# A change to a kernel

A Trainium2 kernel in raw Bass. Each change is traced through the code before it is run; then its result is given, and at the end why.

## The inputs

From the reference program:

~~~python
D_MODEL = 2048
BATCH = 1
SEQ = 128
DEPTH = 1
DEC_BATCH = 1
DEC_SEQ = 256
PAST_LEN = 128
GRID_W = 64
D_MIX = D_MODEL
D_A = D_MIX // 2
D_B = D_MIX - D_A
HEAD_A = 64
H_A = D_A // HEAD_A
CHUNK = 128
H_B = 8
HEAD_B = D_B // H_B
LORA_W = 64
LORA_A = 64
N_SHIFT = 4 * D_A + 2 * LORA_W + 2 * LORA_A
P_IN = N_SHIFT + 2 * D_B
PK_HEADS = 8
D_KEY = 256
HALF_KEY = D_KEY // 2
N_KEYS = 128
N_EXPERTS = N_KEYS * N_KEYS
TOPK = 16
TOKEN_BLOCK = 128
EPS = 1e-6
GN_EPS = 64e-5
kernel_name = "hybrid_rwkv7_chunkgmlp_peer_diffusion_step"
F32 = jnp.float32
_drawn_inputs = setup_inputs
def setup_inputs(seed: int = 0) -> dict:
    key = jax.random.key(seed)
    ks = jax.random.split(key, 40)
    nrm = lambda i, shape, s: jax.random.normal(ks[i], shape, F32) * s
    D = D_MODEL
    return {
        'x_prompt': nrm(0, (BATCH, SEQ, D), 1.0),
        'x_sample': nrm(1, (DEC_BATCH, DEC_SEQ, D), 1.0),
        'c': nrm(2, (DEC_BATCH, D), 1.0),
        'state_fwd': nrm(3, (DEC_BATCH, DEPTH, H_A, HEAD_A, HEAD_A), 0.5),
        'state_bwd': nrm(4, (DEC_BATCH, DEPTH, H_A, HEAD_A, HEAD_A), 0.5),
        'c_ctx': nrm(5, (D,), 1.0),
        'w_ada': nrm(6, (DEPTH, D, 6 * D), 0.5 * D ** -0.5),
        'b_ada': nrm(7, (DEPTH, 6 * D), 0.02),
        'g_pre1': 1.0 + nrm(8, (DEPTH, D), 0.02),
        'g_post1': 1.0 + nrm(9, (DEPTH, D), 0.02),
        'g_pre2': 1.0 + nrm(10, (DEPTH, D), 0.02),
        'g_post2': 1.0 + nrm(11, (DEPTH, D), 0.02),
        'w_in': nrm(12, (DEPTH, D, P_IN), D ** -0.5),
        'mu_shift': jax.random.uniform(ks[13], (DEPTH, N_SHIFT), F32),
        'w0': nrm(14, (DEPTH, 2, D_A), 0.5),
        'w2': nrm(15, (DEPTH, 2, LORA_W, D_A), 0.1),
        'a0': nrm(16, (DEPTH, 2, D_A), 0.3),
        'a2': nrm(17, (DEPTH, 2, LORA_A, D_A), 0.5 * LORA_A ** -0.5),
        'k_k': 0.85 + nrm(18, (DEPTH, D_A), 0.05),
        'k_a': 1.0 + nrm(19, (DEPTH, D_A), 0.05),
        'r_k': nrm(20, (DEPTH, H_A, HEAD_A), 0.1),
        'ln_x_w': 1.0 + nrm(21, (DEPTH, D_A), 0.02),
        'ln_x_b': nrm(22, (DEPTH, D_A), 0.02),
        'ln_v_w': 1.0 + nrm(23, (DEPTH, D_B), 0.02),
        'ln_v_b': nrm(24, (DEPTH, D_B), 0.02),
        'w_s': nrm(25, (DEPTH, H_B, CHUNK, CHUNK), CHUNK ** -0.5),
        'b_s': 1.0 + nrm(26, (DEPTH, H_B, CHUNK), 0.02),
        'w_out': nrm(27, (DEPTH, D_MIX, D), D_MIX ** -0.5),
        'w_query': nrm(28, (DEPTH, D, PK_HEADS * D_KEY), D ** -0.5),
        'sub_keys': nrm(29, (DEPTH, 2, PK_HEADS, N_KEYS, HALF_KEY), HALF_KEY ** -0.5),
        'expert_u': nrm(30, (DEPTH, N_EXPERTS, D), D ** -0.5),
        'expert_v': nrm(31, (DEPTH, N_EXPERTS, D), D ** -0.5),
    }
def setup_inputs(seed=0):
    import zlib
    import numpy as np
    out = dict(_drawn_inputs(seed))
    spreads = {}
    factors = {'state_fwd': 4.32,
     'state_bwd': 3.625,
     'g_post2': 8.0,
     'ln_x_w': 3.137,
     'ln_x_b': 3.403,
     'ln_v_w': 3.161,
     'ln_v_b': 3.412,
     'b_s': 3.206}
    for name, (base, spread) in spreads.items():
        noise = np.random.default_rng([zlib.crc32(name.encode()), seed]).standard_normal(out[name].shape)
        drawn = base * np.exp(spread * noise) if base else spread * noise
        out[name] = jnp.asarray(drawn.astype(out[name].dtype))
    for name, factor in factors.items():
        out[name] = (out[name] * factor).astype(out[name].dtype)
    return out
~~~

## The kernel

This version passes the check below. Parts that the changes do not touch are left out, as marked.

~~~python
from contextlib import ExitStack
import numpy as np
import concourse.bass as bass
from concourse import mybir
F32 = mybir.dt.float32
F32R = mybir.dt.float32r
U32 = mybir.dt.uint32
I32 = mybir.dt.int32
ALU = mybir.AluOpType
ACT = mybir.ActivationFunctionType
AX = mybir.AxisListType
P = 128
D = 2048
KD = D // P
CTX, LAT = 128, 256
T = CTX + LAT
TILES = T // P
GRID_W = 64
GRID_H = LAT // GRID_W
# ... lines 20 to 22 left out
PAIRS = DA // P
# ... lines 24 to 27 left out
TOPK = 16
# ... lines 29 to 71 left out
class Tally:
    def __init__(self, sem, start=0):
        self.sem, self.v = sem, start
# ... lines 75 to 84 left out
    def wait(self, n=None):
# ... lines 86 to 107 left out
def build_program(nc, x_t, c_t, cols_in, tables_in, spread_in, w_ada, w_in, w2a2, w_s, b_s, state_t, w_out, w_query,
                  keys_t, expert_u, expert_v, u_rows, y_out, state_out):
    ctx = ExitStack()
    def sem(name, start=0):
        return Tally(ctx.enter_context(nc.semaphore(name)), start)
    def sb(stack, name, shape, dt=F32):
        return stack.enter_context(nc.sbuf_tensor(name, shape, dt))
    with ctx:
        ps = ctx.enter_context(nc.psum_tensor("ps", [P, 8, 512], F32))
# ... lines 117 to 119 left out
        mod = sb(ctx, "mod", [P, 96, 2])
# ... lines 121 to 151 left out
        class Stream:
# ... lines 153 to 170 left out
            def high(self, act, it, n):
# ... lines 172 to 176 left out
                nc.scalar.activation(self.parts[n % len(self.parts)][0], self.raw[u], ACT.Copy).then_inc(hi_ready.sem, 1)
# ... lines 178 to 203 left out
            def two_drains(self, eng, parts, split, drains):
                first, both = parts[0] // RING, (parts[0] + parts[1]) // RING
                for start, end, drain in ((0, first, drains[0]), (first, both - 1, drains[1])):
                    with eng.Fori(start, end) as it:
# ... lines 208 to 231 left out
        def ada_block(pe, c, w, bank, at, first=True, last=True):
# ... lines 233 to 237 left out
        def finish_modulation(ch, a, b, sums):
            ch.link(nc.vector.tensor_tensor(
                mod[:, a:b, :], sums,
                col("b_ada", a, b - a).rearrange("p (j o) -> p j o", o=1).to_broadcast([P, b - a, 2]), ALU.add))
            for first, gain, scales in ((16, "g_pre1", True), (32, "g_post1", False), (64, "g_pre2", True), (80, "g_post2", False)):
                if a <= first < b:
                    m = mod[:, first:first + 16, :]
                    g = col(gain, 0, 16).rearrange("p (j o) -> p j o", o=1).to_broadcast([P, 16, 2])
                    if scales:
                        ch.done(nc.vector.scalar_tensor_tensor(out=m, in0=m, scalar=1.0, in1=g, op0=ALU.add, op1=ALU.mult))
# ... lines 248 to 250 left out
        class Modulate:
# ... lines 252 to 255 left out
            def vector(self, dve):
# ... lines 257 to 261 left out
                def context(k):
                    dve.wait_ge(dve_to_act.sem, dve_to_act.v + k + 1)
                    nc.vector.tensor_scalar(dst[:, k, 0:CTX], dst[:, k, 0:CTX], mod[:, self.scale_at + k, 0:1],
                                            mod[:, self.shift_at + k, 0:1], ALU.mult, ALU.add).then_inc(ctx_modulated.sem, 1)
# ... lines 266 to 274 left out
            def scalar(self, act):
                dst = self.dst
                ch = Chain(act, act_chain)
                for k in range(KD):
                    act.wait_ge(dve_to_act.sem, dve_to_act.v + k + 1)
                    ch.done(nc.scalar.activation(dst[:, k, CTX:T], dst[:, k, CTX:T], ACT.Identity,
                                                 bias=mod[:, self.shift_at + k, 1:2], scale=mod[:, self.scale_at + k, 1:2]))
                    ch.wait()
                    act.wait_ge(ctx_modulated.sem, ctx_modulated.v + k + 1)
                    nc.scalar.activation(hhi[:, k, :], dst[:, k, :], ACT.Copy).then_inc(act_to_dve.sem, 1)
# ... lines 285 to 289 left out
        with ExitStack() as s_scope, nc.Block() as block:
            row = sb(s_scope, "row", [P, RING, CTX + 2])
            grid = sb(s_scope, "grid", [P, RING, GRID_H + 2, GRID_W + 2])
            near = sb(s_scope, "near", [P, T])
            near2 = sb(s_scope, "near2", [P, LAT])
# ... lines 295 to 297 left out
            PART_ENDS = (5, 10, 14, KD)
            part_of = [sum(k >= end for end in PART_ENDS) for k in range(KD)]
# ... lines 300 to 307 left out
            n3 = near[:, CTX:T].rearrange("p (h w) -> p h w", w=GRID_W)
# ... lines 309 to 384 left out
            def _(act):
# ... lines 386 to 394 left out
                def modulate(k):
                    act.wait_ge(part_scaled.sem, part_of[k] + 1)
                    act.wait_ge(dve_to_act.sem, dve_to_act.v + k + 1)
                    ch.done(nc.scalar.activation(hf[:, k, CTX:T], hf[:, k, CTX:T], ACT.Identity,
                                                 bias=mod[:, k, 1:2], scale=mod[:, KD + k, 1:2]))
                    ch.wait()
                    act.wait_ge(ctx_modulated.sem, ctx_modulated.v + k + 1)
                    nc.scalar.activation(hhi[:, k, :], hf[:, k, :], ACT.Copy).then_inc(act_to_dve.sem, 1)
                for n in range(ADA_FRONT):
# ... lines 404 to 406 left out
                    nc.scalar.activation(ada_rows[:, n % 2, :], ps[:, 2 + n % 2, 0:P], ACT.Copy).then_inc(ada_out.sem, 1)
# ... lines 408 to 419 left out
                def drain_shift(it, u):
# ... lines 421 to 423 left out
                    nc.scalar.activation(z[:, bass.ds(j, 1), :].rearrange("p o t -> p (o t)"), ps[:, u, 0:T],
                                         ACT.Copy, scale=mu1[:, 0, bass.ds(j, 1)])
                    nc.scalar.activation(row[:, u, 1:CTX + 1], ps[:, u, 0:CTX], ACT.Copy)
                    nc.scalar.activation(grid[:, u, 1:GRID_H + 1, 1:GRID_W + 1],
                                         ps[:, u, CTX:T].rearrange("p (h w) -> p h w", w=GRID_W),
                                         ACT.Copy).then_inc(bank_free.sem, 1)
# ... lines 430 to 435 left out
            def _(dve):
# ... lines 437 to 446 left out
                ch.link(nc.vector.tensor_scalar(mu1[:, 0, :], col("mu", 0, NSHIFT), -1.0, 1.0, ALU.mult, ALU.add))
# ... lines 448 to 455 left out
                def finish(part):
                    a, end = part_of.index(part), PART_ENDS[part]
                    size = end - a
                    dve.wait_ge(ada_turned.sem, 2 * end)
                    for first in (a, KD + a):
                        m = mod[:, first:first + size, :]
                        ch.done(nc.vector.tensor_tensor(
                            m, ps[:, SUM_BANK[part], 2 * first:2 * (first + size)].rearrange("p (j s) -> p j s", s=2),
                            col("b_ada", first, size).rearrange("p (j o) -> p j o", o=1).to_broadcast([P, size, 2]), ALU.add))
                    ch.wait()
                    ch.link(nc.vector.scalar_tensor_tensor(
                        out=m, in0=m, scalar=1.0,
                        in1=col("g_pre1", a, size).rearrange("p (j o) -> p j o", o=1).to_broadcast([P, size, 2]),
                        op0=ALU.add, op1=ALU.mult))
# ... lines 470 to 474 left out
                for k in range(KD):
# ... lines 476 to 479 left out
                    nc.vector.tensor_scalar(hf[:, k, 0:CTX], hf[:, k, 0:CTX], mod[:, KD + k, 0:1],
                                            mod[:, k, 0:1], ALU.mult, ALU.add).then_inc(ctx_modulated.sem, 1)
# ... lines 482 to 487 left out
                def drain_shift(it, u):
# ... lines 489 to 494 left out
                    ch.done(nc.vector.tensor_tensor(near[:, 0:CTX], row[:, u, 0:CTX], row[:, u, 2:CTX + 2], ALU.add))
                    ch.done(nc.vector.tensor_tensor(n3, gr[:, 0:GRID_H, 1:GRID_W + 1], gr[:, 2:GRID_H + 2, 1:GRID_W + 1], ALU.add))
                    b = ch.done(nc.vector.tensor_tensor(g3, gr[:, 1:GRID_H + 1, 0:GRID_W], gr[:, 1:GRID_H + 1, 2:GRID_W + 2], ALU.add))
                    ch.wait(b)
                    ch.done(nc.vector.tensor_tensor(near[:, CTX:T], near[:, CTX:T], near2[:, :], ALU.add))
                    zc = z[:, bass.ds(j, 1), 0:CTX].rearrange("p o t -> p (o t)")
                    zl = z[:, bass.ds(j, 1), CTX:T].rearrange("p o t -> p (o t)")
                    nc.vector.scalar_tensor_tensor(out=zc, in0=near[:, 0:CTX], scalar=mu1[:, 1, bass.ds(j, 1)], in1=zc,
                                                   op0=ALU.mult, op1=ALU.add)
                    ch.wait()
                    nc.vector.scalar_tensor_tensor(out=zl, in0=near[:, CTX:T], scalar=mu1[:, 2, bass.ds(j, 1)], in1=zl,
                                                   op0=ALU.mult, op1=ALU.add).then_inc(shifted.sem, 1)
# ... lines 507 to 559 left out
        def front_factors(act, it, d):
# ... lines 561 to 563 left out
            for i, (src, sc) in enumerate(srcs):
                nc.scalar.activation(fac[d][i][:, :], src[:, :], ACT.Exp, scale=sc)
            factors.inc(nc.scalar.activation(half_next[d][:, :], tot[d][:, :], ACT.Exp, scale=-EXP_HALF))
        def front_step(dve, it, n):
            d = n // 4 if n < 8 else (n - 8) // 5
            fc = Chain(dve, front_chain, it, FRONT)
            if n < 8:
                k = n % 4
                fc.n = 7 * d + (0, 3, 4, 7)[k]
                if k == 0:
# ... lines 574 to 576 left out
                    for i in range(TILES):
                        c = slice(i * P, (i + 1) * P)
                        fc.done(nc.vector.tensor_tensor_scan(cum[:, c], table("ones"), sg[d][:, c], 0.0, ALU.mult, ALU.add))
# ... lines 580 to 590 left out
            else:
                k = (n - 8) % 5
                fc.n = 14 + 3 * d + k
                if k == 0:
                    gates.wait(dve, it, d + 3)
                    fc.done(nc.vector.tensor_scalar(kd[d][:, :], aa[d][:, :], colr("k_a", it), ka1[:, bass.ds(it, 1)], ALU.mult, ALU.add))
# ... lines 597 to 609 left out
        with ExitStack() as c_scope, nc.Block() as block:
# ... lines 611 to 618 left out
            squared, squares_sum, root_ready, inverse_ready = sem("squared"), sem("squares_sum"), sem("root_ready"), sem("inverse_ready")
# ... lines 620 to 622 left out
            tanh_done = Tally(tab_in.sem, 16)
# ... lines 624 to 633 left out
            def _(pe):
# ... lines 635 to 637 left out
                for j in range(PAIRS):
                    pe.wait_ge(squared.sem, j + 1)
                    last = pe.matmul(ps[0:16, 6, 0:T], table("heads16")[:, 16 * j:16 * j + 16], norm[:, j, :],
                                     start=(j == 0), stop=(j == PAIRS - 1))
                last.then_inc(squares_sum.sem, 1)
# ... lines 643 to 686 left out
            def _(act):
                nc.scalar.activation(z[:, Z_LW, :], z[:, Z_LW, :], ACT.Tanh).then_inc(tanh_done.sem, 1)
                for j in range(PAIRS):
                    nc.scalar.activation(norm[:, j, :], z[:, Z_K + j, :], ACT.Square, scale=col("k_k", j)).then_inc(squared.sem, 1)
# ... lines 691 to 693 left out
                act.wait_ge(squares_sum.sem, 1)
# ... lines 695 to 697 left out
                def affine(j):
# ... lines 699 to 701 left out
                    nc.scalar.activation(vn[:, j % RING, :], vz[:, j, :], ACT.Identity, bias=col("ln_v_b", j), scale=col("ln_v_w", j)
                                         ).then_inc(vn_ready.sem, 1)
                def copy(j):
# ... lines 705 to 707 left out
                    nc.scalar.activation(vt[:, j % RING, :], ps[:, 2 + j % RING, 0:T], ACT.Copy).then_inc(vt_ready.sem, 1)
# ... lines 709 to 719 left out
            def _(dve):
                ch = Chain(dve, dve_chain)
                ch.done(nc.vector.tensor_scalar(ka1[:, :], col("k_a", 0, PAIRS), -1.0, 1.0, ALU.mult, ALU.add))
# ... lines 723 to 732 left out
                def scale(j):
# ... lines 734 to 738 left out
                def add_bias(j):
                    dve.wait_ge(mixed.sem, j + 1)
                    nc.vector.tensor_tensor(biased[:, j % RING, :].rearrange("p (c t) -> p c t", c=TILES),
                                            ps[:, 4 + j % RING, 0:T].rearrange("p (c t) -> p c t", c=TILES),
                                            bsp[:, j:j + 1, :].to_broadcast([P, TILES, P]), ALU.add).then_inc(bias_added.sem, 1)
# ... lines 744 to 746 left out
                scale(0)
                scale(1)
# ... lines 749 to 752 left out
                for j in range(HB):
                    if j + 2 < HB:
                        scale(j + 2)
# ... lines 756 to 761 left out
            squared.v += PAIRS
            squares_sum.v += 1
# ... lines 764 to 773 left out
        with ExitStack() as d_scope, nc.Block() as block:
# ... lines 775 to 867 left out
            def _(pool):
# ... lines 869 to 874 left out
                for it in range(PAIRS):
                    v_copied.inc(nc.gpsimd.tensor_copy(vs[:, :], zb(Z_V, it)))
                    ch = Chain(pool, pool_chain, it, 2)
                    for g in range(2):
# ... lines 879 to 883 left out
                        init_ready.inc(nc.gpsimd.tensor_tensor(tt[:, g], tt[:, g], e, ALU.add))
# ... lines 885 to 891 left out
                    nc.gpsimd.tensor_scalar(zb(Z_K, it), zb(Z_K, it), colr("ln_x_b", it), None, ALU.add)
                ch.close(PAIRS)
            @block.scalar
            def _(act):
                def ada_copy(it, late):
                    act.wait_ge(ada_used.sem, ADA_FRONT + PER_PAIR * it + (PER_PAIR if late else ADA_EARLY))
                    act.wait_ge(ada_turned.sem, ADA_FRONT + 2 * it + late)
                    nc.scalar.activation(ada_row[:, :], ps[:, 7 if late else 3, 0:P], ACT.Copy).then_inc(ada_out.sem, 1)
                def ada_sums(it, late):
# ... lines 901 to 903 left out
                    nc.scalar.activation(mod[:, a:a + n, :], ps[:, bank, at:at + 2 * n].rearrange("p (j s) -> p j s", s=2),
                                         ACT.Copy).then_inc(ada_kept.sem, 1)
                def keep_factors(it):
                    for d in range(2):
                        toks.wait(act, it, 2 + d)
                        toks_ready.inc(nc.scalar.activation(btok[d][:, :, :, :].rearrange("p a b c -> p (a b c)"),
                                                            ps[:, 1 + d, :], ACT.Copy))
                def keep_values(it):
                    toks.wait(act, it, 1)
                    toks_ready.inc(nc.scalar.activation(vtok[:, :], ps[:, 0, 0:T], ACT.Copy))
                def one(it, more):
                    ada_copy(it, 0)
                    for g in range(GR):
# ... lines 917 to 919 left out
                        tn_ready.inc(nc.scalar.activation(tn[:, g], tiled(ps[:, INIT_BANK[g], 0:T]), ACT.Copy))
# ... lines 921 to 924 left out
                    for n in range(NL * GR):
# ... lines 926 to 929 left out
                        tt_ready.inc(nc.scalar.activation(late(whole(tt, g), g, b), dense(ps[:, 4 + g % 2, 0:TILES * HEAD], b), ACT.Copy))
# ... lines 931 to 936 left out
                    for turn, w in ((0, 2), (2, 1)):
                        n = 0 if turn == 0 else 1
                        for d in range(2):
                            rhs_in.wait(act, it, 2 * n + d + 1)
                            rhs_ready.inc(nc.scalar.activation(rs[d][:, 0:w], ps[:, 0 + d, 0:P * w].rearrange("p (a h v) -> p a h v", a=w, h=2), ACT.Copy))
                        if turn == 0:
                            ada_sums(it, 1)
                        for d in range(2):
                            solved.wait(act, it, 2 * n + d + 1)
                            solved_ready.inc(nc.scalar.activation(sa_[d][:, turn:turn + w],
                                                                  ps[:, 2 + d, 0:P * w].rearrange("p (a h v) -> p a h v", a=w, h=2), ACT.Copy))
# ... lines 948 to 952 left out
                    nc.scalar.activation(zb(Z_R, it), ps[:, 5, 0:T], ACT.Copy).then_inc(y_copied.sem, 1)
# ... lines 954 to 962 left out
            def _(dve):
                def operands_of(it):
# ... lines 965 to 977 left out
                    ch.link(nc.vector.tensor_tensor(kd[0][:, :], kd[0][:, :], kd[1][:, :], ALU.add))
# ... lines 979 to 981 left out
                def one(it, more, behind):
# ... lines 983 to 991 left out
                    for g in (2, 3):
                        scores_masked.wait(dve, it, 9 + g)
                        ch.link(nc.vector.tensor_tensor(tt[:, g], G[:, g, :, 0, :], scan_tables("two1").to_broadcast([P, TILES, P]), ALU.mult))
                        init_ready_dve.inc(nc.vector.tensor_tensor(
                            tt[:, g], tt[:, g], table("ident").rearrange("p (o t) -> p o t", o=1).to_broadcast([P, TILES, P]), ALU.add))
# ... lines 997 to 1009 left out
                    for lv, b in enumerate(LEVELS):
# ... lines 1011 to 1019 left out
                        for g in range(GR):
# ... lines 1021 to 1023 left out
                            tadds.inc(nc.vector.tensor_tensor(t, dense(ps[:, 2 + g % 2, 0:TILES * HEAD], b), t, ALU.add))
# ... lines 1025 to 1031 left out
                    for d in range(2):
# ... lines 1033 to 1038 left out
                        ch.link(nc.vector.tensor_tensor(stm[d][:, :], ps[:, 6 + d, P:2 * P], s0[d][:, 0, :], ALU.add))
# ... lines 1040 to 1243 left out
        def stack_right(stack, name, shape, dt=F32):
            return stack.enter_context(nc.sbuf_tensor(name, shape, dt, side="right"))
        def add_to_residual(branch, squares):
# ... lines 1247 to 1250 left out
            with nc.Block() as block:
                @block.vector
                def _(dve):
                    ch = Chain(dve, dve_chain)
                    scaled = {}
                    def scale(k):
                        scaled[k] = ch.done(nc.vector.tensor_tensor(branch[:, k, :], branch[:, k, :], rstd[:, :], ALU.mult))
                    for k in range(SCALED):
                        scale(k)
                    for k in range(KD):
                        if k + SCALED < KD:
                            scale(k + SCALED)
                        ch.wait(scaled[k])
                        ch.done(nc.vector.tensor_tensor(x[:, k, :], branch[:, k, :], x[:, k, :], ALU.add))
# ... lines 1265 to 1296 left out
        def query_high(act, n):
            act.wait_ge(w_landed[n].sem, 16)
            nc.scalar.activation(whi[:, n], raw[:, n], ACT.Copy).then_inc(w_high.sem, 1)
# ... lines 1300 to 1304 left out
        with ExitStack() as n_scope, nc.Block() as block:
# ... lines 1306 to 1310 left out
            out_gates, squared_out = Tally(v_scaled.sem, HB), Tally(vn_ready.sem, HB)
# ... lines 1312 to 1326 left out
            def _(pe):
                for j in range(PAIRS):
                    pe.matmul(ps[:, j, 0:T], table("head_mean"), z[:, j, :], start=True, stop=True).then_inc(gn_mean.sem, 1)
                for j in range(PAIRS):
                    pe.wait_ge(squared.sem, squared.v + j + 1)
                    last = pe.matmul(ps[0:16, 0, 0:T], table("heads16")[:, 16 * j:16 * j + 16], z[:, Z_V + j, :],
                                     start=(j == 0), stop=(j == PAIRS - 1))
                last.then_inc(squares_sum.sem, 1)
# ... lines 1335 to 1365 left out
            def _(act):
                for j in range(PAIRS):
                    act.wait_ge(gn_dev.sem, j + 1)
                    nc.scalar.activation(z[:, Z_V + j, :], z[:, j, :], ACT.Square).then_inc(squared.sem, 1)
                act.wait_ge(squares_sum.sem, squares_sum.v + 1)
                nc.scalar.activation(inv[:, :], ps[0:16, 0, 0:T], ACT.Sqrt, bias=eps[0:16, 1:2], scale=1.0 / HEAD
                                     ).then_inc(root_ready.sem, 1)
                nc.scalar.activation(hhi[:, PAIRS:KD, :], z[:, Z_U:Z_U + HB, :], ACT.Copy).then_inc(y_high.sem, 1)
                for n in range(RING):
                    st.high(act, 0, n)
                for j in range(PAIRS):
                    act.wait_ge(y_ready.sem, j + 1)
                    nc.scalar.activation(hhi[:, j, :], z[:, j, :], ACT.Copy).then_inc(y_high.sem, 1)
# ... lines 1379 to 1383 left out
                def gated_out(it, u):
                    o = flat(z[:, bass.ds(it * RING + u + OUT_AT, 1), :])
                    nc.scalar.activation(o[:, 0:CTX], ps[:, u, 0:CTX], ACT.Copy,
                                         scale=mod[:, bass.ds(it * RING + u + 32, 1), 0:1].rearrange("p o s -> p (o s)"))
                    nc.scalar.activation(o[:, CTX:T], ps[:, u, CTX:T], ACT.Copy,
                                         scale=mod[:, bass.ds(it * RING + u + 32, 1), 1:2].rearrange("p o s -> p (o s)")
# ... lines 1390 to 1404 left out
            def _(dve):
# ... lines 1406 to 1413 left out
                def scale(j):
                    dve.wait_ge(inverse_spread.sem, inverse_spread.v + j + 1)
                    nc.vector.tensor_tensor(z[:, j, :], z[:, j, :], ps[:, 4 + j % 4, 0:T], ALU.mult).then_inc(heads_scaled.sem, 1)
                def add(j):
                    dve.wait_ge(heads_scaled.sem, heads_scaled.v + j + 1)
                    nc.vector.scalar_tensor_tensor(out=z[:, j, :], in0=z[:, j, :], scalar=col("ln_x_w", j), in1=z[:, Z_K + j, :],
                                                   op0=ALU.mult, op1=ALU.add).then_inc(y_summed.sem, 1)
# ... lines 1421 to 1423 left out
                scale(0)
                for j in range(PAIRS):
                    if j + 1 < PAIRS:
                        scale(j + 1)
                    add(j)
# ... lines 1429 to 1438 left out
                finish_modulation(ch, ADA_FRONT, 96, mod[:, ADA_FRONT:96, :])
                dve.sem_inc(out_gates.sem, 1)
                ch.close()
                def add_square(it, u):
                    dve.wait_ge(squared_out.sem, it * RING + squared_out.v + u + 1)
                    dve.wait_ge(sq_added.sem, it * RING + u + 1)
                    nc.vector.tensor_tensor(square_sum, square_sum, flat(z[:, bass.ds(it * RING + u + Z_U, 1), :]), ALU.add
# ... lines 1446 to 1470 left out
        SETS = LAT // GT
# ... lines 1472 to 1483 left out
        gate_table = nc.dram_tensor("gate_table", [P, NK + PAD, LAT], F32, kind="Internal").ap()
        act_table = nc.dram_tensor("act_table", [P, NK + PAD, LAT], F32, kind="Internal").ap()
# ... lines 1486 to 1491 left out
        slot = halves_at[:, 0:3 * LAT].rearrange("p (a t) -> p a t", a=3)
        htok = sb(ctx, "htok", [P, D])
        act_f = sb(ctx, "act_f", [P, 2, LAT])
# ... lines 1495 to 1519 left out
        def in_bank(a, n, dt=F32):
            part = pick_bank[:, a:a + n]
            part = part if dt == F32 else part.bitcast(dt)
            return part.rearrange("p (s t k) -> p s t k", s=n // ONE, t=TILES)
# ... lines 1524 to 1534 left out
        gate_in = carve(fb_, 2, 2, LAT)
        act_in = carve(fb_, 2, 2, LAT)
        accs = carve(fb_, D)
        vg = [carve(fb_, D) for _ in range(4)]
# ... lines 1539 to 1541 left out
        act_hi, act_lo = [h[:, 0:8, 0:CTX].rearrange("p (r e h) t -> p r e h t", r=2, e=2) for h in (hhi, hlo)]
# ... lines 1543 to 1545 left out
        keys_landed, x_saved, x_back = sem("keys_in"), sem("x_saved"), sem("x_back")
# ... lines 1547 to 1554 left out
        fa_mask, fb_mask, fa_act = sem("fa_mask"), sem("fb_mask"), sem("fa_act")
        table_done, staged = sem("table_done"), sem("staged")
        stage_out = [sem("stage_out0"), sem("stage_out1")]
        ug_landed, ug_used = [sem(f"ug_landed{r}") for r in range(UG)], sem("ug_used")
        vg_landed, vg_used = [sem(f"vg_landed{r}") for r in range(4)], sem("vg_used")
        v_landed = [sem(f"v_landed{r}") for r in range(4)]
        gate_landed = [sem("gate_landed0"), sem("gate_landed1")]
        gated_, act_high, act_split = sem("act_gated"), sem("act_high"), sem("act_split")
        weights_in, weights_ready = sem("weights_in"), sem("weights_ready")
# ... lines 1564 to 1569 stand in the diff
        front_high = Tally(root_ready.sem, 2)
        front_low = [Tally(inverse_ready.sem, 2), Tally(heads_scaled.sem, 2 * PAIRS)]
        FRONT_K = KD // 2
        def raw_at(m):
            return m % 3
        def landings(m):
            return 16 * (m // 3 + 1)
        def low_of(eng, ops, m):
            r = m % 2
            part = slice(0, KD)
            if m < M_SCAT:
                part = slice(FRONT_K, KD)
# ... lines 1582 to 1585 left out
            ops.tensor_tensor(wlo[:, r, part], u_raw[raw_at(m)][:, part], whi[:, r, part].bitcast(F32), ALU.subtract
                              ).then_inc(w_low[r].sem, 1)
        def high_of(act, m):
            r = m % 2
            part = slice(0, KD)
            act.wait_ge(w_landed[raw_at(m)].sem, landings(m))
            act.wait_ge(prod.sem, m - 1)
            if m < M_SCAT:
                part = slice(FRONT_K, KD)
                nc.scalar.activation(whi[:, r, 0:FRONT_K], u_raw[raw_at(m)][:, 0:FRONT_K], ACT.Copy).then_inc(front_high.sem, 1)
            nc.scalar.activation(whi[:, r, part], u_raw[raw_at(m)][:, part], ACT.Copy).then_inc(w_high.sem, 1)
# ... lines 1597 to 1600 left out
        def up_product(pe, m, bank):
            r = m % 2
            for k in range(KD):
                if k == FRONT_K:
                    rest_of_low(pe, m)
                moving_hi, moving_lo = hhi[:, k, CTX:T], hlo[:, k, CTX:T]
# ... lines 1607 to 1610 left out
        def wide_product(pe, r, bank):
            both = bank.rearrange("p (s t) -> p s t", s=2)
            for k in range(KD):
                pe.matmul(both, whi[:, r, k, :], hboth[:, :, k, CTX:T], start=(k == 0), stop=False)
                last = pe.matmul(both[:, 0], wlo[:, r, k, :], hhi[:, k, CTX:T], start=False, stop=(k == KD - 1))
# ... lines 1616 to 1619 left out
        with nc.Block() as block:
            @block.sync
            def _(sp):
# ... lines 1623 to 1677 left out
                    for n in range(4):
                        if n % 2 == 0:
                            j = n // 2
                            sp.wait_ge(act_split.sem, it * 2 + (j + 1))
                            groups(j, it * 4 + (2 * j + 4))
                        sp.wait_ge(w_low[n % 2].sem, it * 2 + (M_DOWN // 2 + 1 + n // 2))
                        load_v(expert_v[bass.ds(it * 4 + (4 + n), 1)].rearrange("o i d -> (o i) d"), n)
                with sp.Fori(0, NK // 4 - 1) as it:
                    down(it)
# ... lines 1687 to 1696 stand in the diff
                    act.wait_ge(prod.sem, m + 1)
                    if g >= 2:
                        act.wait_ge(spilled[g % 2].sem, 16 * (g // 2))
                    nc.scalar.activation(act_f[:, g % 2], ps[:, 2 + g % 2, 0:LAT], ACT.Gelu_apprx_tanh).then_inc(u_out.sem, 1)
                def keep_half(it, n):
                    act.wait_ge(prod.sem, it * TURN_OF + (M_SCAT + n + 1))
                    if isinstance(it, int) and n == 0:
                        act.wait_ge(gates_done.sem, 1)
                    else:
                        act.wait_ge(up_summed.sem, it * TURN_OF + (up_summed.v + n))
                    nc.scalar.activation(up_half, ps[:, 2 + n % 2, LAT:2 * LAT], ACT.Copy).then_inc(up_halved.sem, 1)
# ... lines 1708 to 1712 left out
                for h in range(PKH):
                    m = h * PER_HEAD
                    for n in range(2):
                        act.wait_ge(prod.sem, m + n + 1)
                        nc.scalar.activation(qs[:, n, :], ps[:, n, 0:T], ACT.Copy).then_inc(q_out.sem, 1)
                        if h or n:
                            high_of(act, m + n + 2)
                    if h == 0:
                        for j in range(4):
                            act.wait_ge(ht_turned.sem, j + 1)
                            nc.scalar.activation(htok[:, j * 512:(j + 1) * 512], ps[:, (6, 3)[j % 2], :], ACT.Copy
# ... lines 1724 to 1726 left out
                    for n in range(2):
# ... lines 1728 to 1730 left out
                        nc.scalar.activation(score[:, n, :, :].rearrange("p t k -> p (t k)"), ps[:, 4 + n, 0:T], ACT.Copy
# ... lines 1732 to 1734 left out
                def gate_quad(q):
                    act.wait_ge(fa_mask.sem, q + 1)
                    for t in range(4):
                        f = fa[:, (4 * q) % 8 + t, :]
                        nc.scalar.activation(f, f, ACT.Copy, scale=slot[:, 0, 4 * q + t:4 * q + t + 1]).then_inc(fa_act.sem, 1)
                def copies(q):
# ... lines 1741 to 1744 left out
                    nc.scalar.activation(stage[:, s % 2, :, t0:t0 + 4],
                                         ps[:, (0, 1, 4, 5)[q % 4], :].rearrange("p (t i) -> p i t", t=4),
                                         ACT.Copy).then_inc(staged.sem, 1)
# ... lines 1748 to 1750 left out
                for n in range(UPRE):
# ... lines 1752 to 1756 left out
                    if n == UPRE - 2:
                        act.wait_ge(slots_turned.sem, 1)
                        nc.scalar.activation(slot[:, :, :], ps[:, 4:7, 0:LAT], ACT.Copy).then_inc(slots_here.sem, 1)
# ... lines 1760 to 1777 left out
                def rest(it, n):
# ... lines 1779 to 1786 left out
                    nc.scalar.activation(whi[:, r], source, ACT.Copy).then_inc(w_high.sem, 1)
# ... lines 1788 to 1796 left out
                for n in range(REST - TURNS * TURN_OF):
                    rest(TURNS, n)
                    spill_own(NK - 4 + n)
                    if n == 2:
                        act.wait_ge(gated_.sem, 1)
                        nc.scalar.activation(act_hi[:, 0], by_tile(act_in[:, 0]), ACT.Copy).then_inc(act_high.sem, 1)
# ... lines 1803 to 1805 left out
                def period(it, j, more=True):
                    if more:
# ... lines 1808 to 1810 left out
                        nc.scalar.activation(act_hi[:, (j + 1) % 2], by_tile(act_in[:, (j + 1) % 2]), ACT.Copy).then_inc(act_high.sem, 1)
                        for e in range(2):
# ... lines 1813 to 1815 left out
                            nc.scalar.activation(whi[:, e], v_raw[r], ACT.Copy).then_inc(w_high.sem, 1)
# ... lines 1817 to 1828 left out
                def root(n, ready):
                    act.wait_ge(scale_ready.sem, ready)
                    nc.scalar.activation(tok_sum[:, n:n + 1], tok_sum[:, n:n + 1], ACT.Sqrt, bias=eps[:, 0:1], scale=1.0 / D
                                         ).then_inc(squares_done.sem, 1)
                def evict(tile, ready):
                    act.wait_ge(scale_ready.sem, ready)
                    for c in range(4):
                        nc.scalar.activation(done_tok[:, tile, c * 512:(c + 1) * 512], ps[:, 4 * tile + c, :], ACT.Copy,
                                             scale=tok_sum[:, 1 + tile:2 + tile]).then_inc(evicted.sem, 1)
                sum_squares(0)
                root(1, 1)
                evict(0, 2)
                root(0, 3)
# ... lines 1842 to 1847 stand in the diff
                    for k in range(KD):
                        pe.wait_ge(dve_to_pe.sem, dve_to_pe.v + k + 1)
                        for r in range(2):
                            if k == 0:
                                pe.wait_ge(w_low[r].sem, 1)
                            bank = ps[:, r, 0:T]
                            pe.matmul(bank, whi[:, r, k, :], hhi[:, k, :], start=(k == 0), stop=False)
                            pe.matmul(bank, whi[:, r, k, :], hlo[:, k, :], start=False, stop=False)
                            last = pe.matmul(bank, wlo[:, r, k, :], hhi[:, k, :], start=False, stop=(k == KD - 1))
# ... lines 1857 to 1870 left out
                def up(m, g):
# ... lines 1872 to 1876 left out
                    up_product(pe, m, ps[:, 2 + g % 2, 0:LAT])
                def turn_tokens(j):
                    if j >= 2:
                        pe.wait_ge(ht_out.sem, j - 1)
                    for i in range(4):
                        last = pe.transpose(ps[:, (6, 3)[j % 2], i * P:(i + 1) * P], h2[:, 4 * j + i, 0:CTX], table("ident"))
# ... lines 1883 to 1906 left out
                for n in range(UPRE):
                    up(M_PRE + n, U_PRE + n)
                    if n == UPRE - 2:
# ... lines 1910 to 1912 left out
                        for part, src in enumerate((gates, first, second)):
                            for tile in range(2):
                                last = pe.transpose(ps[:, 4 + part, tile * P:(tile + 1) * P], src[:, 1 + tile, :], table("ident"))
# ... lines 1916 to 1948 left out
                def down(it, b, first=False, last=False):
# ... lines 1950 to 1954 left out
                    for tile in range(2):
                        ah, al = [t[:, b // 2, r, tile, :] for t in (act_hi, act_lo)]
                        for c in range(4):
                            bank, part = ps[:, 4 * tile + c, :], slice(c * 512, (c + 1) * 512)
# ... lines 1959 to 1962 left out
                            pe.matmul(bank, ah, vh[:, part], start=first, stop=False)
                            done = pe.matmul(bank, ah, vl[:, part], start=False, stop=False)
                            done = pe.matmul(bank, al, vh[:, part], start=False, stop=last)
# ... lines 1966 to 1979 left out
                for g in range(4):
# ... lines 1981 to 1984 left out
                    last.then_inc(turned_back.sem, 1)
                pe.wait_ge(evicted.sem, 8)
                for j in range(KD // 2):
                    if j >= 4:
                        pe.wait_ge(added_back.sem, j - 3)
# ... lines 1990 to 1994 left out
                    last.then_inc(turned_back.sem, 1)
            @block.gpsimd
            def _(pool):
# ... lines 1998 to 2011 left out
                        for n in range(2):
                            gather_u(2 * (h - 1) + n)
                pool.wait_ge(idx_ready.sem, 2)
                for s in range(EARLY_DOTS, SLOTS):
                    gather_u(s)
                pool.wait_ge(stage_out[0].sem, 16 * (SETS // 2))
                pool.wait_ge(stage_out[1].sem, 16 * (SETS // 2))
                for s in range(SLOTS):
# ... lines 2020 to 2025 stand in the diff
                    def settle():
                        ch.wait()
                        dve.sem_inc(settled.sem, 1)
                    n = len(srcs)
                    settle()
                    for i in range(n):
                        ch.done(nc.vector.max(values[i][:, 0:8], srcs[i]))
                    settle()
# ... lines 2034 to 2044 left out
                def choose(h, ch):
# ... lines 2046 to 2052 left out
                    for tile in range(TILES):
                        ch.done(nc.vector.tensor_tensor(
                            cand[:, tile], best1[:, tile, :].rearrange("p (a o) -> p a o", o=1).to_broadcast([P, TOPK, TOPK]),
                            best2[:, tile:tile + 1, :].to_broadcast([P, TOPK, TOPK]), ALU.add))
# ... lines 2057 to 2070 left out
                    for s in range(2):
                        for tile in range(TILES):
                            part = onehot[:, s, tile * TOPK:(tile + 1) * TOPK, :]
                            ch.done(nc.vector.tensor_tensor(
                                part, part, whichf[:, s, tile:tile + 1, :].to_broadcast([P, TOPK, TOPK]), ALU.mult))
                    ch.wait()
                    for s, dst in enumerate((first, second)):
                        ch.done(nc.vector.tensor_reduce(dst[:, :, at], onehot[:, s].rearrange("p (t k) j -> p t k j", t=TILES),
                                                        AX.X, ALU.add))
                    ch.wait()
                def indices(ch, at):
# ... lines 2082 to 2084 left out
                    ch.link(nc.vector.tensor_tensor(summed, scaled, first[:, 0, at], ALU.add))
# ... lines 2086 to 2117 left out
                ch.link(nc.vector.tensor_reduce(total, g16, AX.X, ALU.add))
# ... lines 2119 to 2134 left out
                def add_halves(it, n):
# ... lines 2136 to 2139 left out
                    nc.vector.tensor_tensor(act_f[:, r], ps[:, 2 + r, 0:LAT], up_half, ALU.add
# ... lines 2141 to 2190 left out
                def weigh(it, n, first=False):
                    dve.wait_ge(vg_landed[n].sem, it * 16 + 16)
                    if first:
                        nc.vector.tensor_scalar(accs[:, :], vg[n], dots[:, 0:1], None, ALU.mult).then_inc(vg_used.sem, 1)
                        return
                    dve.wait_ge(vg_used.sem, it * 4 + n)
                    nc.vector.scalar_tensor_tensor(out=accs[:, :], in0=vg[n], scalar=dots[:, bass.ds(it * 4 + n, 1)], in1=accs[:, :],
                                                   op0=ALU.mult, op1=ALU.add).then_inc(vg_used.sem, 1)
# ... lines 2199 to 2221 left out
                def reduced(tile, done):
                    dve.wait_ge(squares_done.sem, done)
                    nc.vector.tensor_reduce(tok_sum[:, 1 + tile:2 + tile], tok_part[:, tile, :], AX.X, ALU.add).then_inc(scale_ready.sem, 1)
# ... lines 2225 to 2230 left out
                nc.vector.scalar_tensor_tensor(out=vg[0], in0=accs[:, :], scalar=1.0, in1=accs[:, :], op0=ALU.mult, op1=ALU.mult,
# ... lines 2232 to 2235 left out
                reduced(1, 4)
                inverted(2, 5)
                dve.wait_ge(x_back.sem, 16)
                for g in range(4):
                    dve.wait_ge(turned_back.sem, g + 1)
                    for i in range(4):
                        k = 4 * g + i
                        part = x[:, k, 0:CTX]
                        last = nc.vector.scalar_tensor_tensor(out=part, in0=ps[:, g, i * P:(i + 1) * P], scalar=mod[:, 80 + k, 0:1],
                                                              in1=part, op0=ALU.mult, op1=ALU.add)
# ... lines 2246 to 2257 stand in the diff
    def chan(a):
        return np.ascontiguousarray(np.asarray(a).reshape(-1, P).T)
    def blocks(w):
        w = np.asarray(w)
        return np.ascontiguousarray(w.reshape(KD, P, -1, P).transpose(2, 1, 0, 3))
    g = {k: np.asarray(v) for k, v in i.items()}
    xs = np.concatenate([g["x_prompt"][0], g["x_sample"][0]], 0)
    cc = np.stack([g["c_ctx"], g["c"][0]], 0)
# ... lines 2266 to 2290 left out
OUTS = {"y_out": ((P, KD, T), "float32"), "state_out": ((PAIRS, P, 2, HEAD), "float32")}
def kernel(**inputs):
# ... lines 2293 to 2302 left out
    y = np.asarray(got["y_out"]).transpose(2, 1, 0).reshape(T, D)
    st = np.asarray(got["state_out"]).reshape(PAIRS, 2, HEAD, 2, HEAD).transpose(3, 0, 1, 4, 2)
    st = st.reshape(2, 1, 1, 2 * PAIRS, HEAD, HEAD)
    return (np.ascontiguousarray(y[None, :CTX]), np.ascontiguousarray(y[None, CTX:]),
            np.ascontiguousarray(st[0]), np.ascontiguousarray(st[1]))
~~~

## The check

Each version is built for the chip and then run in the instruction-level simulator with its race detector on. The run must end, and the outputs must be finite and agree with the reference within bounds. A version can fail by a data race, a semaphore race, a deadlock, NaN or inf, wrong values, a read of memory that it has not written, or a refusal by the build. The simulator fills memory that was never written with NaN and refuses most reads of bytes that still belong to an earlier tile. The race detector takes semaphore waits and drains, with what follows from them, as order. Queue order serves between TensorE's matmuls and transposes, except in the row-tile case below; on another engine it does not order a compute instruction's write after an earlier compute instruction's read, whatever the distance. It also counts as data races, when nothing orders them, two engines on one PSUM bank and 32-partition quadrant, reads included; two matmuls from different row tiles of one tiling mode into one bank and quadrant; and two Pool instructions in which different Q7 cores both read or both write the same 16 partitions, the cores being counted from each operand's start partition. A wait on an engine's compute instruction covers its earlier compute instructions. Most reads of SBUF or PSUM bytes last written under another tensor's name are refused, padding included.

## Change 1, to the kernel above

~~~diff
--- before.py
+++ after.py
@@ -1564,6 +1564,9 @@
         sums_ready, squares_done, scale_ready = sem("sums_ready"), sem("squares_done"), sem("scale_ready")
         evicted, turned_back, added_back = sem("evicted"), sem("turned_back"), sem("added_back")
         stores_y = sem("stores_y")
+        odd_scaled, odd_added = Tally(squares_sum.sem, 2), Tally(squared.sem, 2 * PAIRS)
+        odd = vg[2].rearrange("p (j t) -> p j t", t=LAT)
+        Y_PARTS = ((0, 4), (4, 8), (8, 12), (12, 14), (14, 16))
         up_half = rstd[:, 0:LAT]
         up_summed, up_halved = Tally(vt_ready.sem, HB), Tally(mixed.sem, HB)
         ctx_scaled = Tally(vn_turned.sem, HB)
@@ -1687,10 +1690,11 @@
                 sp.wait_ge(ug_used.sem, SLOTS)
                 sp.wait_ge(x_saved.sem, 16)
                 sp.dma_start(x[:, :, :], x_kept).then_inc(x_back.sem, 16)
-                for k in range(0, KD, 4):
-                    sp.wait_ge(added_back.sem, 4 + 2 * (k // 4 + 1))
-                    sp.dma_start(y_out[:, k:k + 4, :], x[:, k:k + 4, :]).then_inc(stores_y.sem, 16)
-                sp.wait_ge(stores_y.sem, 16 * (KD // 4))
+                for k, end in Y_PARTS:
+                    sp.wait_ge(added_back.sem, 4 + end // 2)
+                    sp.wait_ge(odd_added.sem, odd_added.v + end // 2)
+                    sp.dma_start(y_out[:, k:end, :], x[:, k:end, :]).then_inc(stores_y.sem, 16)
+                sp.wait_ge(stores_y.sem, 16 * len(Y_PARTS))
             @block.scalar
             def _(act):
                 def gelu(m, g):
@@ -1842,6 +1846,10 @@
                 sum_squares(1)
                 root(2, 5)
                 evict(1, 6)
+                for j in range(KD // 2):
+                    act.wait_ge(turned_back.sem, 4 + j + 1)
+                    nc.scalar.activation(odd[:, j, :], ps[:, (4 + j) % 8, LAT:2 * LAT], ACT.Copy, scale=mod[:, 80 + 2 * j + 1, 1:2]
+                                         ).then_inc(odd_scaled.sem, 1)
             @block.tensor
             def _(pe):
                 def first_queries():
@@ -2020,6 +2028,11 @@
                     if s >= 4:
                         pool.wait_ge(vg_used.sem, s - 3)
                     gather(v_rows, s, vg[s % 4], vg_landed[s % 4])
+                pool.wait_ge(x_back.sem, 16)
+                for j in range(KD // 2):
+                    pool.wait_ge(odd_scaled.sem, odd_scaled.v + j + 1)
+                    part = x[:, 2 * j + 1, CTX:T]
+                    nc.gpsimd.tensor_tensor(part, odd[:, j, :], part, ALU.add).then_inc(odd_added.sem, 1)
             @block.vector
             def _(dve):
                 def best16(ch, srcs, spares, values, indices):
@@ -2246,12 +2259,9 @@
                     last.then_inc(added_back.sem, 1)
                 for j in range(KD // 2):
                     dve.wait_ge(turned_back.sem, 4 + j + 1)
-                    for i in range(2):
-                        k = 2 * j + i
-                        part = x[:, k, CTX:T]
-                        last = nc.vector.scalar_tensor_tensor(out=part, in0=ps[:, (4 + j) % 8, i * LAT:(i + 1) * LAT],
-                                                              scalar=mod[:, 80 + k, 1:2], in1=part, op0=ALU.mult, op1=ALU.add)
-                    last.then_inc(added_back.sem, 1)
+                    part = x[:, 2 * j, CTX:T]
+                    nc.vector.scalar_tensor_tensor(out=part, in0=ps[:, (4 + j) % 8, 0:LAT], scalar=mod[:, 80 + 2 * j, 1:2],
+                                                   in1=part, op0=ALU.mult, op1=ALU.add).then_inc(added_back.sem, 1)
         w_scope.close()
         h_scope.close()
 def lay_out(i):
~~~

### Trace

1. The diff, hunk by hunk.
   - Names: `odd_scaled` takes over `squares_sum.sem` from 2; `odd_added` takes over `squared.sem` from 2 * PAIRS; `odd` is `vg[2]` viewed as [P, 8, 256]; `Y_PARTS` has five ranges of k.
   - sync: the y stores go from four to five, and each waits on `added_back` and on `odd_added`.
   - scalar: eight new activations read `ps[:, (4 + j) % 8, LAT:2 * LAT]`, write `odd[:, j, :]` and increment `odd_scaled`.
   - gpsimd: after the last gather it waits for `x_back`, then does eight adds of `odd[:, j, :]` into `x[:, 2 * j + 1, CTX:T]`, incrementing `odd_added`.
   - vector: the inner loop over i goes; only k = 2j remains, from `ps[:, (4 + j) % 8, 0:LAT]`, with one `added_back` increment per j.

2. Semaphore bases. `squares_sum` gets one increment in the block with `squares_sum.v += 1`, from `last.then_inc(squares_sum.sem, 1)`, and one in the later norm block, where the waiter uses `squares_sum.v + 1`. The total is 2, which matches the start of 2. `squared` gets PAIRS from the first block and PAIRS from the norm block (waited as `squared.v + j + 1`), so 2 * PAIRS. The old producers lie in earlier blocks, so the values stand before this use as far as the printed lines show.

3. Counts for the stores. `added_back` gets 4 from the context groups and 8 from the j loop, 12 in all. The store of (0, 4) waits for 4 + 2 = 6 and `odd_added` base + 2, which covers j = 0 and 1, so k = 0..3. The middle one (8, 12) waits for 10 and base + 6. The last (14, 16) waits for 12 and base + 8. The final wait is 16 * 5 = 80, and five DMAs give 80. No count falls short, so no hang comes from here.

4. Does the chain of waits close a cycle? PE at j >= 4 waits `added_back` >= j - 3, that is 1 for j = 4 and 4 for j = 7, all supplied by context groups. ACT waits only on `turned_back`, and Pool waits on ACT. DVE does not wait on either of them. No cycle appears.

5. Bytes of `odd`. `vg[2]` has D = 2048 floats per partition, and 8 * 256 = 2048, so the view fits. Earlier contents come from gathers and are read by `weigh`. Could ACT overwrite before the last `weigh` read? The first new ACT write waits for `turned_back` >= 5, which PE reaches only after the context transposes of g = 0..3. Those transposes presumably take the finished `accs`, but lines 1981 to 1984 are left out. On the ACT queue before it, `root(2, 5)` waits on `scale_ready`, and DVE raises that after the `scalar_tensor_tensor` into `vg[0]`, printed after the weighing; a wait on an engine's compute instruction covers its earlier compute instructions. `scale_ready` 5 follows `reduced(1, 4)`, later than that point, so the `weigh` reads are done. The gather into `vg[2]` landed before `weigh` through `vg_landed`. That overwrite is ordered.

6. Pool's operands: both inputs and the output are in SBUF, so no PSUM rule is met. `x_back` orders the reload of `x` before the add. For j = 0 it waits for `odd_scaled` base + 1, for j = 7 base + 8; each reads the slice written by that ACT instruction. Writes go to odd k, DVE writes even k and the context columns, so the bytes are disjoint. All operands start at partition 0, so each Q7 core keeps its own 16 partitions, as the Trainium skill's GPSIMD reference describes.

7. ACT's operands: a PSUM read of 256 fp32 columns with a [P, 1] scale from `mod`, and an SBUF write. That is legal, and the form is already used in `gated_out`. Values: `Copy` with scale gives mod * ps, then the add gives the old sum, so the arithmetic is preserved.

8. PSUM banks of the tail. For j = 0..7 the bank (4 + j) % 8 is 4, 5, 6, 7, 0, 1, 2, 3. PE puts two blocks of 256 columns in it, k = 2j at 0:256 and k = 2j + 1 at 256:512. A bank holds 512 fp32, so both blocks are in one bank, on all 128 partitions. Before the change DVE alone read both.

9. What now orders the two readers of that bank? DVE: `dve.wait_ge(turned_back.sem, 4 + j + 1)`, then reads `ps[:, (4 + j) % 8, 0:LAT]`. ACT: `act.wait_ge(turned_back.sem, 4 + j + 1)`, then reads `ps[:, (4 + j) % 8, LAT:2 * LAT]`. For j = 0 both wait for 5 and both touch bank 4; for j = 3 both wait for 8 and touch bank 7; for j = 7 both wait for 12 and touch bank 3. The columns are disjoint, yet the bank and all four quadrants are the same.

10. Is there an indirect order? ACT's instruction j increments `odd_scaled`, which only Pool awaits; Pool increments `odd_added`, which only SP awaits. DVE's instruction j increments `added_back`, which SP awaits at 6 and above and PE at 1 to 4. ACT waits on none of these beyond `turned_back`. For j = 4, PE's wait on `added_back` >= 1 covers only context group 0, hence neither access of any j. No path leads from either reader to the other. The Trainium skill's PSUM page says a ScalarE read with a VectorE read in one bank and quadrant raises the collision error, disjoint columns included.

11. PE's writes against these readers: banks 4..7 for j < 4 come after `evicted` >= 8, and banks 0..3 for j >= 4 come after the context reads by `added_back`. Each of the eight banks is written once in this loop, so PE does not meet the new readers.

12. Weighing. Semaphores, space, values and the reuse of `vg[2]` hold. The one fault is step 9: ACT and DVE reading one PSUM bank in the same quadrants with nothing between them, for all eight j. Under the check's rule this should be reported as a data race on any schedule, at the first j where both reads are seen. The forecast is a PSUM bank conflict.

Verdict before the run: it fails with a data race (chance of passing: 3 in 100).

### Result

The version failed with a data race.

~~~text
PsumBankConflict: PSUM bank conflict (core 0): Activation READ(ps) and the earlier DVE READ(ps) both use PSUM bank 4, partitions 0-31, and nothing orders them: the earlier instruction is DVE instruction #2755 and engine Activation is only synchronized with DVE instructions through #2738.
Prior Instruction I-24126 : DVE TensorScalarPtr wait:S[turned_back]>=5 out=[dt.float32@x_set+128:[[6144, 128], [1, 256]]] in=[dt.float32@ps_set+2048:[[4096, 128], [1, 256]], dt.float32@mod_set+161:[[192, 128], [1, 1]], dt.float32@x_set+128:[[6144, 128], [1, 256]]] op0=AluOpType.mult reverse0=False op1=AluOpType.add reverse1=False apply_transpose=False is_tensor_scalar_addr=False is_scalar_tensor_tensor=True is_tensor_tensor_scan=False negate_second_output=False  update:S[added_back]++1
Current Instruction I-15350 : ACT Activation wait:S[turned_back]>=5 out=[dt.float32@work_set+8192:[[16384, 128], [1, 256]]] in=[dt.float32@ps_set+2304:[[4096, 128], [1, 256]], 0, dt.float32@mod_set+163:[[192, 128], [1, 1]], 0] func=ActivationFunctionType.Copy  update:S[squares_sum]++1
~~~

## Trying a fix

Step 9 found it, with step 10: at `turned_back` 5, DVE #2755 reads `ps_set+2048` and Activation reads `ps_set+2304`, both bank 4; Activation knows DVE only through #2738. Each j needs an order, so Activation should await that j's `added_back` increment, number 4 + j + 1.

~~~diff
--- before.py
+++ after.py
@@ -1849,4 +1849,5 @@
                 for j in range(KD // 2):
                     act.wait_ge(turned_back.sem, 4 + j + 1)
+                    act.wait_ge(added_back.sem, 4 + j + 1)
                     nc.scalar.activation(odd[:, j, :], ps[:, (4 + j) % 8, LAT:2 * LAT], ACT.Copy, scale=mod[:, 80 + 2 * j + 1, 1:2]
                                          ).then_inc(odd_scaled.sem, 1)
~~~

DVE raises `added_back` to 4 + j + 1 with its read of bank (4 + j) % 8, so Activation's read of that bank follows it for all eight j. DVE waits on neither Activation's new reads nor Pool, and PE needs only counts 1 to 4, so no cycle closes. All increments come from DVE in order. The remaining risk is a hidden overlap of `odd` with a buffer carved in left-out lines, or a wrong inherited semaphore base. Chance of passing: 88 in 100.

The patched version passed the check.

The pass confirms that one wait per j orders the two reads of each bank, and that the names, bases and counts in the forecast hold in the simulator; the patched version was not run on a chip. The patch cures the fault. It gives up the overlap of the two engines on one bank, while DVE may still read the next bank beside ACT. The reverse wait, DVE on `odd_scaled`, was not tested.

## Why change 1 failed

The deciding rule stands in the check, which counts two engines on one PSUM bank and quadrant, reads included. The Trainium skill's PSUM page measured ScalarE reads against VectorE reads, disjoint columns included: they raise the error and mostly return wrong data when they overlap, so a chip is exposed too (not run). Before the change DVE alone read both halves of every bank in this loop, so no second reader needed an order.

The trace in hindsight. The forecast was right. Step 9 decided it, and step 10 closed the indirect routes; both hold. Recounted: PE's waits on `added_back` are 1 to 4 for j = 4 to 7, all met by context groups; the stores' waits run from 6 to 12; 8 * 256 = 2048 fills `vg[2]`. Step 5 rested partly on left-out lines, as it says of the transposes of `accs`, and step 2 on there being no unseen increments of the reused semaphores. The failing run showed only the first fault and could not settle those doubts. The patched version keeps `odd`, `odd_scaled`, `odd_added` and the new stores, and its pass shows no second fault behind the first.

To carry over. When a drain of PSUM is divided between ScalarE and VectorE, check that no bank and quadrant is read by both with nothing that orders the two reads, whatever each engine waits for: split by bank or by quadrant rather than by columns, or order the two reads.
